# Transformer blocks with mixed attention and streamed split-precision weights

A Trainium2 kernel in Tile, and a series of changes to it. Each change is traced through the code, then its result is given.

The kernel runs a block with three mixing branches and an MLP, then two further layers, on 256 tokens of width 1024. Weights stream from DRAM through `raw` tiles into `whi`/`wlo` pairs, and TensorE forms most products from high and low float32r parts in PSUM tiles of tags `acc`, `aux` and `bank`. Attention heads and some transposes and loads are Python generators in `sides`; each `tick()` resumes every one of them once, in list order, between groups of weight matmuls. ScalarE and VectorE evict PSUM and split results into high and low parts. Data dependences and the slots of each tag order the engines.

## The inputs

The reference program's inputs, by name, type and shape:

~~~text
x: float32 [1, 256, 1024]
mem: float32 [1, 256, 1024]
g_mix: float32 [1, 1024]
g_mem: float32 [1, 1024]
w_in: float32 [1, 1024, 10240]
conv_w: float32 [1, 3, 1024]
w_conv_out: float32 [1, 1024, 1024]
w_sb_out: float32 [1, 1024, 1024]
q_norm_g: float32 [1, 256]
k_norm_g: float32 [1, 256]
w_mem_kv: float32 [1, 1024, 2048]
w_x_out: float32 [1, 1024, 1024]
w_out: float32 [1, 1024, 1024]
g_mlp: float32 [1, 1024]
w_up: float32 [1, 1024, 4096]
w_down: float32 [1, 4096, 1024]
w_in_2: float32 [2, 1024, 3592]
w_out_2: float32 [2, 1024, 1024]
w_ff1_2: float32 [2, 1024, 4096]
w_ff2_2: float32 [2, 4096, 1024]
ln1_g_2: float32 [2, 1024]
ln1_b_2: float32 [2, 1024]
ln2_g_2: float32 [2, 1024]
ln2_b_2: float32 [2, 1024]
b_forget_2: float32 [2, 8]
ret_gn_g_2: float32 [2, 4, 128]
~~~

## The kernel

This version passes the check below. Parts that the changes do not touch are left out, as marked.

~~~python
from contextlib import ExitStack
import numpy as np
import concourse.bass as bass
import concourse.tile as tile
from concourse import mybir
from concourse._compat import with_exitstack
F32 = mybir.dt.float32
F32R = mybir.dt.float32r
BF16 = mybir.dt.bfloat16
AF = mybir.ActivationFunctionType
ALU = mybir.AluOpType
AX = mybir.AxisListType
D = 1024
S = 256
DFF = 4096
NB = 5
RB = 5
WMAX = 2112
EPS = 1e-6
LN_EPS = 1e-5
ALPHA = 4.0 ** 0.25
EXPLN = "natural_log_exp_and_others"
SIGM = "sigmoid_and_others"
SILU = "silu_and_others"
# ... lines 25 to 65 left out
def build_plan():
    plan = []
    def wa(key, w, l, c0, n=256):
        plan.append((key, w, l, 0, 8, c0, n))
    def wb(key, w, l, c0, k0):
        plan.append((key, w, l, 128 * k0, 4, c0, 512))
    def mlp(tag, wu, wd, l):
        for n in range(2):
            for j in range(2):
                wb((tag, "up", n, j), wu, l, 512 * n, 4 * j)
        for g in range(2, 8):
            for c in (2 * g, 2 * g + 1):
                wa((tag, "up", c), wu, l, 256 * c)
            for n in range(2):
                wb((tag, "dn", g - 2, n), wd, l, 512 * n, 4 * (g - 2))
        for n in range(2):
            for g in (6, 7):
                wb((tag, "dn", g, n), wd, l, 512 * n, 4 * g)
# ... lines 84 to 86 left out
    for i in range(4):
# ... lines 88 to 91 left out
        wa(("cb", i), "w_in", 0, 1024 + 256 * i)
    def wbb(key, w, c0):
        for j in range(2):
            wb((*key, j), w, 0, c0, 4 * j)
# ... lines 96 to 130 left out
def pack_weights(inputs):
    plan = build_plan()
    flat = np.empty(sum(128 * k * n for _, _, _, _, k, _, n in plan), np.float32)
    o = 0
    for _, w, l, r0, k, c0, n in plan:
        for h in range(2):
            r = r0 + 64 * k * h
            m = 64 * k * n
            flat[o:o + m].reshape(128, k // 2, n)[:] = (
                inputs[w][l, r:r + 64 * k, c0:c0 + n].reshape(k // 2, 128, n).transpose(1, 0, 2))
            o += m
    return flat
class Stream:
    def __init__(self, nc, raw_pool, w_pool, flat):
        self.nc, self.raw_pool, self.w_pool, self.flat = nc, raw_pool, w_pool, flat
        self.plan = [(p[0], p[4], p[6]) for p in build_plan()]
        self.dma_i = self.split_i = self.used = self.freed = self.off = 0
        self.raws, self.tiles = {}, {}
        self.main = []
        self.extra = None
        self.extra_used = -1
    def lend(self, pool, last):
        self.extra = (pool, [p[0] for p in self.plan].index(last))
        self.extra_used = -1
    def slot(self, c):
        if self.extra is not None and c <= self.extra[1] and self.extra_used < self.freed:
            return 2
        return 1 if len(self.main) < NB or self.main[-NB] < self.freed else 0
    def room(self):
        c, h = divmod(self.split_i, 2)
        return c < len(self.plan) and (h == 1 or self.slot(c) > 0)
    def load(self, upto=RB):
        while self.dma_i < min(2 * len(self.plan), self.split_i + upto):
            _, k, n = self.plan[self.dma_i // 2]
            m = k * n // 2
            r = self.raw_pool.tile([128, WMAX // 2], F32, tag="raw", name="raw")[:, :m]
            self.nc.sync.dma_start(r, self.flat[self.off:self.off + 128 * m].rearrange("(p m) -> p m", p=128))
            self.off += 128 * m
            self.raws[self.dma_i] = r
            self.dma_i += 1
    def piece(self):
# ... lines 172 to 174 left out
        if h == 0:
# ... lines 176 to 180 left out
            self.tiles[c] = tuple(p.tile([128, WMAX], F32R, tag=t, name=t) for t in ("whi", "wlo"))
# ... lines 182 to 187 left out
    def pump(self, n):
        if self.split_i // 2 - self.used < 3:
            n += 1
        for _ in range(n):
            if self.room():
                self.piece()
    def get(self, key):
        c = self.used
        assert self.plan[c][0] == key, (self.plan[c][0], key)
        while self.split_i < 2 * (c + 1):
            assert self.room()
            self.piece()
        self.used += 1
        _, k, n = self.plan[c]
        return tuple(t[:, :k * n].rearrange("p (k n) -> p k n", n=n) for t in self.tiles.pop(c))
    def free(self, n=1):
        self.freed += n
@with_exitstack
def block_kernel(ctx: ExitStack, tc: tile.TileContext, a: dict, out: bass.AP, upto=None, dbg=None):
    nc = tc.nc
    ctx.enter_context(tc.manual_schedule())
    def pool(stack, name, bufs=1, side="left", space=None):
        kw = {} if space is None else {"space": space}
        return stack.enter_context(tc.tile_pool(name=name, bufs=bufs, side=side, reuse_waits="tile", **kw))
# ... lines 212 to 220 left out
    def acc():
        return accp.tile([128, 512], F32, tag="acc", name="acc")
    def psum_mode(banks):
        psum.close()
        cur_ps[0] = (pool(psum, "aux", 4 // banks, space=bass.MemoryType.PSUM), banks)
    def aux():
        assert cur_ps[0][1] == 2
        return cur_ps[0][0].tile([128, 1024], F32, tag="aux", name="aux")
    def bank():
        assert cur_ps[0][1] == 1
        return cur_ps[0][0].tile([128, 512], F32, tag="bank", name="bank")
    psum_mode(2)
    W = Stream(nc, rp, wp, a["wpack"])
    sides = []
    def tick(n=1):
        for g in list(sides):
            if next(g, "end") == "end":
                sides.remove(g)
        W.pump(n)
    def start_side(g, now=True):
        if now:
            if next(g, "end") == "end":
                return
        sides.append(g)
    def finish(gens):
        while any(g in sides for g in gens):
            tick(0)
    def drain_sides():
        while sides:
            tick(0)
    cur_set = [None]
    def act_set(name):
        if cur_set[0] != name:
            nc.scalar.preload_act_table_set(name)
            cur_set[0] = name
    def tt(o, x, y, op):
        nc.vector.tensor_tensor(o, x, y, op=op)
    def stt(o, x, s, y, op0, op1):
        nc.vector.scalar_tensor_tensor(out=o, in0=x, scalar=s, in1=y, op0=op0, op1=op1)
    def split(hi, lo, src):
        nc.scalar.copy(hi, src)
        tt(lo, src, hi.bitcast(F32), ALU.subtract)
    def split_scaled(hi, lo, src, s):
        nc.scalar.mul(hi, src, s)
        stt(lo, src, s, hi.bitcast(F32), ALU.mult, ALU.subtract)
    def mm3(o, lh, ll, rh, rl, first, last):
        nc.tensor.matmul(o, lhsT=lh, rhs=rh, start=first, stop=False, skip_group_check=True)
        nc.tensor.matmul(o, lhsT=lh, rhs=rl, start=False, stop=False, skip_group_check=True)
        nc.tensor.matmul(o, lhsT=ll, rhs=rh, start=False, stop=last, skip_group_check=True)
    def heads(o, q, k):
        hs = [slice(64 * h, 64 * h + 64) for h in range(2)]
        for i, (a, b) in enumerate(((0, 0), (0, 1), (1, 0))):
            for h in range(2):
                nc.tensor.matmul(o[:, h, :], lhsT=q[a][hs[h]], rhs=k[b][hs[h]], start=i == 0, stop=i == 2,
                                 skip_group_check=True)
    def mm(o, l, r, first=True, last=True):
        nc.tensor.matmul(o, lhsT=l, rhs=r, start=first, stop=last, skip_group_check=True)
    def unit_a(o, w, nt, x):
        for k in range(8):
            ns = slice(nt * 128, nt * 128 + 128)
            mm3(o, w[0][:, k, ns], w[1][:, k, ns], x[0][:, k, :], x[1][:, k, :], k == 0, k == 7)
    def unit_b(o, w, t, x, k0=0, first=True, last=True):
        nk = w[0].shape[1]
        ts = slice(t * 128, t * 128 + 128)
        for k in range(nk):
            mm3(o, x[0][:, k0 + k, ts], x[1][:, k0 + k, ts], w[0][:, k, :], w[1][:, k, :],
                first and k == 0, last and k == nk - 1)
    def stream_w(key, x, evict):
        w = W.get(key)
        for nt in range(2):
            p = acc()
            ns = slice(nt * 128, nt * 128 + 128)
            for k in range(8):
                wide = lambda: mm(p.rearrange("p (s t) -> p s t", s=2), w[0][:, k, ns], x[2][:, k], k == 0, k == 7)
                if k < 7:
                    wide()
                mm(p[:, 0:S], w[1][:, k, ns], x[0][:, k, :], False, False)
                if k == 7:
                    wide()
            if nt:
                W.free()
            evict(nt, p.rearrange("p (s t) -> p t s", s=2))
            if not nt:
                tick()
    def stream_a(key, x):
        w = W.get(key)
        p = acc()
        pv = p.rearrange("p (n t) -> p n t", n=2)
        unit_a(pv[:, 0, :], w, 0, x)
        tick()
        unit_a(pv[:, 1, :], w, 1, x)
        W.free()
        return pv
    def stream_b(key, x, evict=None):
        p = [acc(), acc()]
        for j in range(2):
            w = W.get((*key, j))
            for t in range(2):
                unit_b(p[t], w, t, x, 4 * j, j == 0, j == 1)
                if t:
                    W.free()
                if j and evict is not None:
                    evict(t, p[t])
                if not (j and t):
                    tick()
        return p
    xt = ap.tile([128, 2, D], F32, tag="tok8", name="x")
    act_set(EXPLN)
    st0 = ExitStack()
    ph0 = pool(st0, "ph0", side="right")
    xsrc = a["x"][0].rearrange("(t p) d -> p t d", p=128)
    for h in range(2):
        (nc.sync, nc.scalar)[h].dma_start(xt[:, 0, 512 * h:512 * h + 512], xsrc[:, 0, 512 * h:512 * h + 512])
    gmix = ph0.tile([128, D], F32, name="gmix")
    nc.sync.dma_start(gmix, a["g_mix"][0].partition_broadcast(128))
    ident = kp.tile([128, 128], F32, name="ident")
# ... lines 337 to 340 left out
    mh = kp.tile([128, 4], F32, name="mh")
    nc.gpsimd.memset(mh, -0.5)
    wz = ph0.tile([128, 512], BF16, name="wz")
    nc.vector.memset(wz, 0.0)
    warm = acc()
    for _ in range(13):
        nc.tensor.matmul(warm, lhsT=wz[:, 0:128], rhs=wz, start=True, stop=True)
    def rstd_of(o, ss, n, scale, eps):
        v = sm.tile([128, 4], F32, tag="v", name="v")
        nc.vector.tensor_scalar(v[:, :n], ss, scale, eps, op0=ALU.mult, op1=ALU.add)
        nc.gpsimd.tensor_tensor(o, v[:, :n], mh[:, :n], op=ALU.pow)
    def transposes(o, src, n):
        for k in range(n):
            nc.tensor.transpose(o[:, k * 128:(k + 1) * 128], src[:, k * 128:(k + 1) * 128], ident)
    def to_T(src, xT, t):
        ts = slice(t * 128, t * 128 + 128)
        for h in range(2):
            p = acc()
            transposes(p, src[:, 512 * h:512 * h + 512], 4)
            ks = slice(4 * h, 4 * h + 4)
            split(xT[0][:, ks, ts], xT[1][:, ks, ts], p.rearrange("p (k t) -> p k t", k=4))
    def rms_tok(src, gb, dst):
        ss = sm.tile([128, 1], F32, tag="ss", name="ss")
        rs = sm.tile([128, 1], F32, tag="rs", name="rs")
        nc.scalar.activation(dst, src, AF.Square, accum_out=ss)
        rstd_of(rs, ss, 1, 1.0 / D, EPS)
        stt(dst, src, rs, gb, ALU.mult, ALU.mult)
    def new_xT():
        xT = ap.tile([128, 8, 2, S], F32R, tag="xT", name="xT")
        return xT[:, :, 0, :], xT[:, :, 1, :], xT
    hT = new_xT()
    ht = [ph0.tile([128, D], F32, name=f"ht{t}") for t in range(2)]
    ss = sm.tile([128, 2], F32, tag="ss2", name="ss2")
    rs = sm.tile([128, 1], F32, tag="rs", name="rs")
    for h in range(2):
        hs = slice(512 * h, 512 * h + 512)
        nc.scalar.activation(ht[0][:, hs], xt[:, 0, hs], AF.Square, accum_out=ss[:, h:h + 1])
    tt(ss[:, 0:1], ss[:, 0:1], ss[:, 1:2], ALU.add)
    rstd_of(rs, ss[:, 0:1], 1, 1.0 / D, EPS)
    for h in range(2):
        hs = slice(512 * h, 512 * h + 512)
        stt(ht[0][:, hs], xt[:, 0, hs], rs, gmix[:, hs], ALU.mult, ALU.mult)
    W.pump(0)
    to_T(ht[0], hT, 0)
    W.pump(0)
    def h_side():
        rms_tok(xt[:, 1, :], gmix, ht[1])
        yield
        yield
        to_T(ht[1], hT, 1)
        st0.close()
    start_side(h_side())
    yst = ExitStack()
    yp = pool(yst, "ycur")
    mp = pool(yst, "merged")
    def ycur(name):
        return (yp.tile([128, 8, S], F32R, tag="yh", name=name + "h", bufs=2),
                yp.tile([128, 8, S], F32R, tag="yl", name=name + "l", bufs=2))
    v = None
    for n in range(2):
        ws = [W.get(("sv", n, j)) for j in range(2)]
        pp = [acc(), acc()]
        for t, j in ((0, 0), (0, 1), (1, 0), (1, 1)) if n == 0 else ((0, 0), (1, 0), (0, 1), (1, 1)):
            unit_b(pp[t], ws[j], t, hT, 4 * j, j == 0, j == 1)
            if t == 1:
                W.free()
            tick()
            if j == 1:
                if v is None:
                    finish(sides)
                    v = ap.tile([128, 2, D], F32, tag="tok8", name="v")
# ... lines 412 to 414 left out
    smask = sp.tile([128, 768], F32, name="smask")
    dmask = sp.tile([128, 128], F32, name="dmask")
    nc.gpsimd.dma_start(smask, a["c1"][:, 128:896])
    nc.gpsimd.dma_start(dmask, a["c1"][:, 896:1024])
    cw = sp.tile([128, 8, 3], F32, name="cw")
    nc.gpsimd.dma_start(cw, a["conv_w"])
    qs = tuple(sp.tile([128, 2, S], F32R, name=f"q{i}") for i in range(2))
    kb = tuple(sp.tile([128, 2, S], F32R, name=f"kb{i}") for i in range(2))
    u = sp.tile([128, 2, S + 2], F32, name="u")
# ... lines 424 to 426 left out
    def sb_pair(g, nt, delay, gap):
# ... lines 428 to 432 left out
        e = sp.tile([128, 768], F32, tag="e", name="e")
        r = sp.tile([128, 768], F32, tag="r", name="r", bufs=2)
# ... lines 435 to 454 left out
        pt = sp.tile([128, 2, 384], F32, tag="pt", name="pt")
# ... lines 456 to 460 left out
        for h in range(2):
            c = (2 * pair + h) * 64
            oo = o[64 * h:64 * h + 64, 0:256]
            mm(oo, v[:, 0, c:c + 64], pt[:, h, 128:384], True, False)
            mm(oo[:, 128:256], v[:, 1, c:c + 64], pt[:, h, 0:128], False, True)
        split(osb[0][:, pair, :], osb[1][:, pair, :], o[:, 0:256])
    for i in range(4):
        p = stream_a(("sq", i), hT)
        split_scaled(qs[0], qs[1], p, 0.125)
        tick()
        p = stream_a(("sk", i), hT)
        split(kb[0], kb[1], p)
        tick()
        sides.append(sb_pair(i, 0, 2, 3))
        sides.append(sb_pair(i, 1, 6, 4))
        p = stream_a(("ch", i), hT)
        chs = sp.tile([128, 2, S], F32, tag="chs", name="chs")
        nc.scalar.copy(chs, p)
        tick()
        p = stream_a(("cc", i), hT)
        tt(u[:, :, 2:], p, chs, ALU.mult)
        cv = sp.tile([128, 2, S], F32, tag="cv", name="cv")
        for nt in range(2):
            ct = 2 * i + nt
            nc.vector.tensor_scalar(cv[:, nt, :], u[:, nt, 0:S], cw[:, ct, 0:1], None, op0=ALU.mult)
            stt(cv[:, nt, :], u[:, nt, 1:S + 1], cw[:, ct, 1:2], cv[:, nt, :], ALU.mult, ALU.add)
            stt(cv[:, nt, :], u[:, nt, 2:S + 2], cw[:, ct, 2:3], cv[:, nt, :], ALU.mult, ALU.add)
        tick()
        p = stream_a(("cb", i), hT)
        tt(cv, p, cv, ALU.mult)
        split(yc[0][:, 2 * i:2 * i + 2, :], yc[1][:, 2 * i:2 * i + 2, :], cv)
        tick()
    merged = mp.tile([128, 2, D], F32, name="merged")
    def gate(b, n, dst):
        def evict(t, p):
            act_set(SIGM)
            nc.scalar.activation(dst[:, t, :], p, AF.Sigmoid)
        stream_b(("gate", b, n), hT, evict)
        tick()
    gst = ExitStack()
    gp = pool(gst, "gate")
    for n in range(2):
        sg = gp.tile([128, 2, 512], F32, tag="sg", name="sg")
        gate(0, n, sg)
        stream_b(("wy", 0, n), yc,
                 lambda t, p: tt(merged[:, t, 512 * n:512 * n + 512], p, sg[:, t, :], ALU.mult))
        tick()
    drain_sides()
    st1.close()
    st3 = ExitStack()
    mtp = pool(st3, "memld", side="right")
    memT = ycur("memT")
    def mem_side():
        gm = mtp.tile([128, D], F32, name="gmem")
        nc.sync.dma_start(gm, a["g_mem"][0].partition_broadcast(128))
        mt = [mtp.tile([128, D], F32, name=f"mem{t}") for t in range(2)]
# ... lines 517 to 520 left out
        mn = [mtp.tile([128, D], F32, name=f"mn{t}") for t in range(2)]
# ... lines 522 to 524 left out
        yield
        for t in range(2):
            to_T(mn[t], memT, t)
            yield
    start_side(mem_side())
    for n in range(2):
        ns = slice(512 * n, 512 * n + 512)
        sg = gp.tile([128, 2, 512], F32, tag="sg", name="sg")
        gate(1, n, sg)
        def evict(t, p):
            tt(sg[:, t, :], p, sg[:, t, :], ALU.mult)
            tt(merged[:, t, ns], merged[:, t, ns], sg[:, t, :], ALU.add)
        stream_b(("wy", 1, n), osb, evict)
        tick()
    drain_sides()
    st3.close()
    st2 = ExitStack()
    xp = pool(st2, "xattn", side="right")
    gq = xp.tile([128, S], F32, name="gq")
    gk = xp.tile([128, S], F32, name="gk")
    nc.gpsimd.dma_start(gq, a["q_norm_g"][0].partition_broadcast(128))
    nc.gpsimd.dma_start(gk, a["k_norm_g"][0].partition_broadcast(128))
    ox = ycur("ox")
    def qk_prep(p, g, tag):
        n = [xp.tile([128, 2, S], F32, tag="n" + tag, name="n" + tag, bufs=2) for _ in range(2)]
        ss = sm.tile([128, 4], F32, tag="xss", name="xss")
        rs = sm.tile([128, 4], F32, tag="xrs", name="xrs")
        at = [(t, c, slice(S * c, S * c + S)) for t in range(2) for c in range(2)]
        for i, (t, c, cs) in enumerate(at):
            nc.scalar.activation(n[c][:, t, :], p[t][:, cs], AF.Square, accum_out=ss[:, i:i + 1])
        rstd_of(rs, ss, 4, 1.0 / S, EPS)
        for i, (t, c, cs) in enumerate(at):
            stt(n[c][:, t, :], p[t][:, cs], rs[:, i:i + 1], g, ALU.mult, ALU.mult)
        return n
    def qk_T(n, tag):
        pT = aux()
        for d in range(2):
            for t in range(2):
                nc.tensor.transpose(pT[:, 256 * d + 128 * t:256 * d + 128 * t + 128], n[:, t, 128 * d:128 * d + 128], ident)
        r = tuple(xp.tile([128, 2, S], F32R, tag=f"T{tag}{i}", name=f"T{tag}{i}") for i in range(2))
        split(r[0], r[1], pT[:, 0:512].rearrange("p (d t) -> p d t", d=2))
        return r
    def x_head(h, box):
        c = h % 2
        yield
        yield
        while c and "s0" not in box:
            yield
        kT = qk_T(box["kn"][c], "k")
        while "qn" not in box:
            yield
        qn = box["qn"][c]
        yield
        if c == 0:
            yield
        qT = qk_T(qn, "q")
        yield
        s = aux()[:, 0:512].rearrange("p (q k) -> p q k", q=2)
        for q in range(2):
            qsl = slice(128 * q, 128 * q + 128)
            for d in range(2):
                mm3(s[:, q, :], qT[0][:, d, qsl], qT[1][:, d, qsl], kT[0][:, d, :], kT[1][:, d, :], d == 0, d == 1)
        box[f"s{c}"] = True
        mx = sm.tile([128, 2], F32, tag="mx", name="mx")
        nc.vector.tensor_reduce(mx, s, AX.X, ALU.max)
        nc.vector.tensor_scalar(mx, mx, -0.0625, None, op0=ALU.mult)
        yield
        e = xp.tile([128, 2, S], F32, tag="nk", name="e", bufs=2)
        su = sm.tile([128, 2], F32, tag="su", name="su")
        act_set(EXPLN)
        for q in range(2):
            nc.scalar.activation(e[:, q, :], s[:, q, :], AF.Exp, scale=0.0625, bias=mx[:, q:q + 1],
                                 accum_out=su[:, q:q + 1])
        nc.vector.reciprocal(su, su)
        for q in range(2):
            nc.vector.tensor_scalar(e[:, q, :], e[:, q, :], su[:, q:q + 1], None, op0=ALU.mult)
        yield
        yield
        pT = aux()
        for kk in range(2):
            for q in range(2):
                nc.tensor.transpose(pT[:, 256 * kk + 128 * q:256 * kk + 128 * q + 128], e[:, q, 128 * kk:128 * kk + 128], ident)
        P = tuple(xp.tile([128, 2, S], F32R, tag=f"P{i}", name=f"P{i}") for i in range(2))
        split(P[0], P[1], pT[:, 0:512].rearrange("p (d t) -> p d t", d=2))
        yield
        while "v" not in box:
            yield
        yield
        vv = [x[:, :, S * c:S * c + S] for x in box["v"]]
        o = aux()[:, 0:512].rearrange("p (d q) -> p d q", d=2)
        for d in range(2):
            ds = slice(128 * d, 128 * d + 128)
            for m in range(2):
                mm3(o[:, d, :], vv[0][:, m, ds], vv[1][:, m, ds], P[0][:, m, :], P[1][:, m, :], m == 0, m == 1)
        split(ox[0][:, 2 * h:2 * h + 2, :], ox[1][:, 2 * h:2 * h + 2, :], o)
    for h in range(2):
        box = {}
        p = stream_b(("xk", h), memT)
        box["kn"] = qk_prep(p, gk, "k")
        sides.extend(x_head(2 * h + c, box) for c in range(2))
        tick()
        p = stream_b(("xq", h), hT)
        box["qn"] = qk_prep(p, gq, "q")
        tick()
        p = stream_b(("xv", h), memT)
        vv = tuple(xp.tile([128, 2, 512], F32R, tag=f"v{i}", name=f"v{i}") for i in range(2))
        for t in range(2):
            split(vv[0][:, t, :], vv[1][:, t, :], p[t])
        box["v"] = vv
        tick()
    gst.close()
    g2 = pool(yst, "g2").tile([128, 2, D], F32, name="g2")
    for n in range(2):
        gate(2, n, g2[:, :, 512 * n:512 * n + 512])
    drain_sides()
    st2.close()
    st4 = ExitStack()
    np1 = pool(st4, "nrm1", side="right")
    x1 = ap.tile([128, 2, D], F32, tag="tok8", name="x1")
    for t in range(2):
        nc.sync.dma_start(x1[:, t, :], xsrc[:, t, :])
    gmlp = np1.tile([128, D], F32, name="gmlp")
    nc.sync.dma_start(gmlp, a["g_mlp"][0].partition_broadcast(128))
    mT = ycur("mT")
    def proj_quad(chunks, x, half, before=None, orders=((0, 1, 2, 3), (0, 1, 2, 3))):
        ws = [(W.get(key), n, j) for key, n, j in chunks]
        for t in range(2):
            pp = [bank(), bank()]
            seen = set()
            for i, c in enumerate(orders[t]):
                w, n, j = ws[c]
                if before is not None and i == 2 and t == 0:
                    before()
                unit_b(pp[n], w, t, x, 4 * j, n not in seen, n in seen)
                if t == 1:
                    W.free()
                if n in seen:
                    half(t, n, pp[n])
                seen.add(n)
                tick(1)
    def rms_half(t, n, bank, xtok, gb, dst, xT, cell):
        ns = slice(512 * n, 512 * n + 512)
        if n == 0:
            cell[t] = sm.tile([128, 2], F32, tag="ss2", name="ss2")
        tt(xtok[:, t, ns], bank, xtok[:, t, ns], ALU.add)
        nc.scalar.activation(dst[:, ns], xtok[:, t, ns], AF.Square, accum_out=cell[t][:, n:n + 1])
        if n == 1:
            ss = sm.tile([128, 1], F32, tag="ss", name="ss")
            rs = sm.tile([128, 1], F32, tag="rs", name="rs")
            tt(ss, cell[t][:, 0:1], cell[t][:, 1:2], ALU.add)
            rstd_of(rs, ss, 1, 1.0 / D, EPS)
            stt(dst, xtok[:, t, :], rs, gb, ALU.mult, ALU.mult)
            sides.append(late_T(dst, xT, t))
    def late_T(src, xT, t):
        for _ in range(3):
            yield
        to_T(src, xT, t)
    def merge_half(t, n, bank):
        ns = slice(512 * n, 512 * n + 512)
        tt(g2[:, t, ns], bank, g2[:, t, ns], ALU.mult)
        tt(merged[:, t, ns], merged[:, t, ns], g2[:, t, ns], ALU.add)
        sides.append(late_half(t, n))
    def late_half(t, n):
        yield
        p = acc()
        transposes(p, merged[:, t, 512 * n:512 * n + 512], 4)
        ks, ts = slice(4 * n, 4 * n + 4), slice(128 * t, 128 * t + 128)
        split(mT[0][:, ks, ts], mT[1][:, ks, ts], p.rearrange("p (k t) -> p k t", k=4))
    h2T = new_xT()
    h2 = [np1.tile([128, D], F32, name=f"h2_{t}") for t in range(2)]
    cell = {}
    psum_mode(1)
    proj_quad([(("wy", 2, n, j), n, j) for n in range(2) for j in range(2)], ox, merge_half)
    proj_quad([(("wo", n, j), n, j) for n in range(2) for j in range(2)], mT,
              lambda t, n, bank: rms_half(t, n, bank, x1, gmlp, h2[t], h2T, cell), lambda: finish(list(sides)))
    yst.close()
    def mlp(tag, xT, half, on_start):
        st = ExitStack()
        tmp = lambda: hp.tile([128, D], F32, tag="r", name="r", bufs=2)
        hp = pool(st, "mlp" + str(tag))
        W.lend(pool(st, "wts" + str(tag)), (tag, "dn", 7, 1))
        hid = {}
        def new_hid(g):
            hid[g] = tuple(hp.tile([128, 4, S], F32R, tag=f"hid{i}", name=f"hid{i}", bufs=3) for i in range(2))
        def relu2(dst, src):
            nc.scalar.activation(dst, src, AF.Relu)
            nc.scalar.activation(dst, dst, AF.Square)
        def tok_side(t, r):
            yield
            yield
            yield
            ts = slice(t * 128, t * 128 + 128)
            for g in range(2):
                p = acc()
                transposes(p, r[:, 512 * g:512 * g + 512], 4)
                split(hid[g][0][:, :, ts], hid[g][1][:, :, ts], p.rearrange("p (k t) -> p k t", k=4))
        ws = [(n, j, W.get((tag, "up", n, j))) for n in range(2) for j in range(2)]
        new_hid(0)
        new_hid(1)
        for t in range(2):
            p = [bank(), bank()]
            r = hp.tile([128, D], F32, tag="r", name="r", bufs=2)
            for n, j, w in ws:
                unit_b(p[n], w, t, xT, 4 * j, j == 0, j == 1)
                if t == 1:
                    W.free()
                if j:
                    relu2(r[:, 512 * n:512 * n + 512], p[n])
                    if n:
                        sides.append(tok_side(t, r))
                tick(1)
            if t == 0:
                on_start(st)
        pd = None
        def down(g, n, t, w):
            unit_b(pd[t][n], w, t, hid[g], 0, g == 0, g == 7)
        for g in range(2, 8):
            new_hid(g)
            for cc in range(2):
                r = hp.tile([128, D], F32, tag="r", name="r", bufs=2)
                rv = r[:, 0:512].rearrange("p (n t) -> p n t", n=2)
                stream_w((tag, "up", 2 * g + cc), xT,
                         lambda nt, h: nc.vector.tensor_reduce(rv[:, nt, :], h, AX.X, ALU.add))
                relu2(rv, rv)
                split(hid[g][0][:, 2 * cc:2 * cc + 2, :], hid[g][1][:, 2 * cc:2 * cc + 2, :], rv)
                tick()
            if pd is None:
                pd = [[bank(), bank()] for _ in range(2)]
            for n in range(2):
                w = W.get((tag, "dn", g - 2, n))
                for t in range(2):
                    down(g - 2, n, t, w)
                    if t == 1:
                        W.free()
                    tick()
        ws = [(W.get((tag, "dn", g, n)), g, n) for n in range(2) for g in (6, 7)]
        for t in range(2):
            for w, g, n in ws:
                down(g, n, t, w)
                if t == 1:
                    W.free()
                if g == 7:
                    half(t, n, pd[t][n], tmp)
                tick(1)
        W.extra = None
        st.close()
    x2T = [None]
    def res_half(t, n, bank, tmp):
        if x2T[0] is None:
            x2T[0] = new_xT()
        ns = slice(512 * n, 512 * n + 512)
        tt(x1[:, t, ns], bank, x1[:, t, ns], ALU.add)
        if n == 1:
            sides.append(late_T(x1[:, t, :], x2T[0], t))
    b2 = ExitStack()
    selst = ExitStack()
    c2s = {}
    def open_b2(st):
        st4.close()
        cp = pool(b2, "c2", side="right")
        for nm, sh, dt in (("cst", [128, C2W], F32), ("sel", [128, 8, 128], F32R), ("chl", [128, S], F32R),
                           ("gnp", [128, 2, 4], F32)):
            c2s[nm] = cp.tile(sh, dt, name=nm)
        selr = pool(selst, "selr", side="right").tile([128, 8, 128], F32, name="selr")
        nc.gpsimd.dma_start(selr, a["sel"])
        nc.gpsimd.dma_start(c2s["cst"], a["c2"])
        nc.gpsimd.dma_start(c2s["gnp"], a["ret_gn_g_2"])
        nc.vector.memset(c2s["chl"].bitcast(F32), 0.0)
        sides.append(sel_side(selr))
    def sel_side(selr):
        for _ in range(6):
            yield
        nc.scalar.copy(c2s["sel"], selr)
        selst.close()
    mlp("m0", h2T, res_half, open_b2)
    if upto == 1:
        drain_sides()
        for t in range(2):
            nc.sync.dma_start(out[0, t * 128:(t + 1) * 128, :], x1[:, t, :])
        b2.close()
        return
    sel, chl, gnp = c2s["sel"], c2s["chl"], c2s["gnp"]
    def cc_(n):
        return c2s["cst"][:, C2[n][0]:C2[n][1]]
    def ln_half(t, n, bank, xtok, gb, bb, xT, cell, tmp, fin=None):
        ns = slice(512 * n, 512 * n + 512)
        if n == 0:
            cell[t] = sm.tile([128, 2], F32, tag="lsum", name="lsum")
        nc.vector.scalar_tensor_tensor(out=xtok[:, t, ns], in0=xtok[:, t, ns], scalar=ALPHA, in1=bank, op0=ALU.mult,
                                       op1=ALU.add, accum_out=cell[t][:, n:n + 1])
        if n == 0:
            return
        nm = sm.tile([128, 1], F32, tag="nm", name="nm")
        ss = sm.tile([128, 1], F32, tag="ss", name="ss")
        rs = sm.tile([128, 1], F32, tag="rs", name="rs")
        nc.vector.tensor_scalar(nm, cell[t][:, 0:1], cell[t][:, 1:2], -1.0 / D, op0=ALU.add, op1=ALU.mult)
        sq, z = tmp(), tmp()
        nc.scalar.activation(sq, xtok[:, t, :], AF.Square, bias=nm, accum_out=ss)
        stt(z, xtok[:, t, :], nm, gb, ALU.add, ALU.mult)
        rstd_of(rs, ss, 1, 1.0 / D, LN_EPS)
        for h in range(2):
            hs = slice(512 * h, 512 * h + 512)
            stt(xtok[:, t, hs], z[:, hs], rs, bb[:, hs], ALU.mult, ALU.add)
            if fin is not None:
                fin(t, hs)
        if fin is None:
            sides.append(late_T(xtok[:, t, :], xT, t))
    xtok = x1
    xT = x2T[0]
    for l in range(2):
        st = ExitStack()
        p2 = pool(st, f"mix{l}")
        def T(shape, dt, tag, bufs=1):
            return p2.tile(shape, dt, tag=tag, name=tag, bufs=bufs)
        bf = T([128, 8], F32, "bf")
        nc.gpsimd.dma_start(bf, a["b_forget_2"][l].partition_broadcast(128))
        mix = (T([128, 8, S], F32R, "mixh"), T([128, 8, S], F32R, "mixl"))
        qr = T([128, 2, 512], F32, "ta")
        kr = T([128, 2, 512], F32, "tb")
        fy = T([128, 2, 8], F32, "fy")
        def rotary(dst, src, t):
            nh = src.shape[1] // 128
            x4 = src.rearrange("p (h c d) -> p h c d", h=nh, c=2)
            cos = cc_("cos")[:, 64 * t:64 * t + 64]
            sin = cc_("sin")[:, 128 * t:128 * t + 128].rearrange("p (c d) -> p c d", c=2)
            tmp = T([128, 512], F32, "on", 2)[:, 0:128 * nh]
            d4 = dst.rearrange("p (h c d) -> p h c d", h=nh, c=2)
            t4 = tmp.rearrange("p (h c d) -> p h c d", h=nh, c=2)
            tt(d4, x4, cos.unsqueeze(1).unsqueeze(1).to_broadcast([128, nh, 2, 64]), ALU.mult)
            tt(t4, x4[:, :, ::-1, :], sin.unsqueeze(1).to_broadcast([128, nh, 2, 64]), ALU.mult)
            tt(dst, dst, tmp, ALU.add)
# ... lines 856 to 886 left out
        def csum_side():
            yield
            yield
            p = acc()
            mm(p[0:8, 0:256], fa[:, 0, :], cc_("tri"), True, False)
            mm(p[0:8, 128:256], fa[:, 1, :], cc_("tri")[:, 0:128], False, True)
            for r in (0, 64):
                nc.scalar.copy(chl[r:r + 8, :], p[0:8, 0:256])
                tt(chl[r + 32:r + 40, :], p[0:8, 0:256], chl[0:8, :].bitcast(F32), ALU.subtract)
# ... lines 896 to 922 left out
        fqs = tuple(fp.tile([128, 2, S], F32R, name=f"fq{i}") for i in range(2))
        fkb = tuple(fp.tile([128, 2, S], F32R, name=f"fk{i}") for i in range(2))
        fv = [None]
        fox = []
        def fox_pair(g, nt, z_at, e_at, t_at, pv_at):
# ... lines 928 to 940 left out
            mx = sm.tile([128, 4], F32, tag="fmx", name="fmx")
# ... lines 942 to 947 left out
            e = fp.tile([128, 2, 384], F32, tag="fe", name="fe")
            su = sm.tile([128, 4], F32, tag="fsu", name="fsu")
# ... lines 950 to 964 left out
            pt = fp.tile([128, 2, 384], F32, tag="fpt", name="fpt", bufs=2)
# ... lines 966 to 976 left out
        for i in range(2):
# ... lines 978 to 985 left out
            sides.extend(fox[-2:])
        def val(key, dst):
            pp = [acc(), acc()]
            for j in range(2):
                w = W.get((l, key, j))
                for t in range(2):
                    unit_b(pp[t], w, t, xT, 4 * j, j == 0, j == 1)
                    if t:
                        W.free()
                    if j:
                        nc.scalar.copy(dst[:, t, :], pp[t])
                    tick()
# ... lines 998 to 1002 left out
        def ret_side():
# ... lines 1004 to 1018 left out
            for t in range(2):
                p = ps[t]
                bst = sm.tile([128, 4, 6], F32, tag="gst", name="gst")
                mv = sm.tile([128, 4, 2], F32, tag="gmv", name="gmv")
                rs = sm.tile([128, 4], F32, tag="grs", name="grs")
# ... lines 1024 to 1064 left out
        def mix_half(t, n, bank):
            if nT[0] is None:
                nT[0] = new_xT()
            ln_half(t, n, bank, xtok, gb, bb, nT[0], cellm,
                    lambda: lp.tile([128, D], F32, tag="tmp", name="tmp", bufs=2))
# ... lines 1070 to 1074 left out
        gb = lp.tile([128, D], F32, name="gb")
        bb = lp.tile([128, D], F32, name="bb")
# ... lines 1077 to 1082 left out
        def on_start(s2):
            q = pool(s2, f"lnp{l}")
            gb2[0] = q.tile([128, D], F32, name="gb2")
            gb2[1] = q.tile([128, D], F32, name="bb2")
            nc.gpsimd.dma_start(gb2[0], a["ln2_g_2"][l].partition_broadcast(128))
            nc.gpsimd.dma_start(gb2[1], a["ln2_b_2"][l].partition_broadcast(128))
        nT2 = [None]
        def mlp_half(t, n, bank, tmp):
            if lastl:
                ln_half(t, n, bank, xtok, gb2[0], gb2[1], None, cellf, tmp,
                        lambda t, hs: nc.sync.dma_start(out[0, t * 128:(t + 1) * 128, hs], xtok[:, t, hs]))
                return
            if nT2[0] is None:
                nT2[0] = new_xT()
            ln_half(t, n, bank, xtok, gb2[0], gb2[1], nT2[0], cellf, tmp)
# ... lines 1098 to 1103 left out
_SMALL = ["x", "mem", "g_mix", "g_mem", "q_norm_g", "k_norm_g", "g_mlp", "ln1_g_2", "ln1_b_2", "ln2_g_2", "ln2_b_2",
          "b_forget_2"]
def lay_out(inputs):
    inputs = {n: np.asarray(v) for n, v in inputs.items()}
    arrays = {n: np.ascontiguousarray(inputs[n]) for n in _SMALL}
    arrays["conv_w"] = np.ascontiguousarray(inputs["conv_w"][0].reshape(3, 8, 128).transpose(2, 1, 0))
    arrays["ret_gn_g_2"] = np.ascontiguousarray(inputs["ret_gn_g_2"].transpose(2, 0, 1))
    arrays["c1"], arrays["c2"], arrays["sel"] = make_consts()
    arrays["wpack"] = pack_weights(inputs)
    return arrays
def kernel(**inputs):
# ... lines 1115 to 1118 left out
    for name, arr in lay_out(inputs).items():
        arrays[f"in_{name}_dram"] = arr
        args[name] = nc.dram_tensor(f"in_{name}_dram", arr.shape, mybir.dt.from_np(arr.dtype), kind="ExternalInput").ap()
    out = nc.dram_tensor("out_0_dram", (1, S, D), F32, kind="ExternalOutput").ap()
# ... lines 1123 to 1127 left out
~~~

## The check

Each version is built for the chip and then run in the instruction-level simulator with its race detector on. The run must end, and the outputs must be finite and agree with the reference within bounds. A version can fail by a data race (a PSUM bank conflict among them), a semaphore race, a deadlock, NaN or inf, wrong values, a read of memory that it has not written, or a refusal by the build. The simulator fills memory that was never written with NaN and refuses most reads of bytes that still belong to an earlier tile. Tile gives a tile its slot at its first write; tiles of one tag take their slots in the order in which the code first writes them, while other ready work may be reordered; a deadlock over slots is found when the kernel is built.

## Change 1, to the kernel above

~~~diff
--- before.py
+++ after.py
@@ -285,23 +285,6 @@
         for k in range(nk):
             mm3(o, x[0][:, k0 + k, ts], x[1][:, k0 + k, ts], w[0][:, k, :], w[1][:, k, :],
                 first and k == 0, last and k == nk - 1)
-    def stream_w(key, x, evict):
-        w = W.get(key)
-        for nt in range(2):
-            p = acc()
-            ns = slice(nt * 128, nt * 128 + 128)
-            for k in range(8):
-                wide = lambda: mm(p.rearrange("p (s t) -> p s t", s=2), w[0][:, k, ns], x[2][:, k], k == 0, k == 7)
-                if k < 7:
-                    wide()
-                mm(p[:, 0:S], w[1][:, k, ns], x[0][:, k, :], False, False)
-                if k == 7:
-                    wide()
-            if nt:
-                W.free()
-            evict(nt, p.rearrange("p (s t) -> p t s", s=2))
-            if not nt:
-                tick()
     def stream_a(key, x):
         w = W.get(key)
         p = acc()
@@ -366,8 +349,7 @@
         rstd_of(rs, ss, 1, 1.0 / D, EPS)
         stt(dst, src, rs, gb, ALU.mult, ALU.mult)
     def new_xT():
-        xT = ap.tile([128, 8, 2, S], F32R, tag="xT", name="xT")
-        return xT[:, :, 0, :], xT[:, :, 1, :], xT
+        return (ap.tile([128, 8, S], F32R, tag="xTh", name="xTh"), ap.tile([128, 8, S], F32R, tag="xTl", name="xTl"))
     hT = new_xT()
     ht = [ph0.tile([128, D], F32, name=f"ht{t}") for t in range(2)]
     ss = sm.tile([128, 2], F32, tag="ss2", name="ss2")
@@ -578,6 +560,7 @@
         if c == 0:
             yield
         qT = qk_T(qn, "q")
+        yield
         yield
         s = aux()[:, 0:512].rearrange("p (q k) -> p q k", q=2)
         for q in range(2):
@@ -741,11 +724,10 @@
         for g in range(2, 8):
             new_hid(g)
             for cc in range(2):
+                p = stream_a((tag, "up", 2 * g + cc), xT)
                 r = hp.tile([128, D], F32, tag="r", name="r", bufs=2)
                 rv = r[:, 0:512].rearrange("p (n t) -> p n t", n=2)
-                stream_w((tag, "up", 2 * g + cc), xT,
-                         lambda nt, h: nc.vector.tensor_reduce(rv[:, nt, :], h, AX.X, ALU.add))
-                relu2(rv, rv)
+                relu2(rv, p)
                 split(hid[g][0][:, 2 * cc:2 * cc + 2, :], hid[g][1][:, 2 * cc:2 * cc + 2, :], rv)
                 tick()
             if pd is None:
~~~

The change deletes `stream_w`, runs the MLP up-projection of `g` 2 to 7 through `stream_a`, splits the `xT` tile into `xTh` and `xTl`, and adds one `yield` after `qk_T(qn, "q")` in `x_head`. Two things are to be checked: whether each `e` under tag `nk` gets its slot without waiting on a transpose queued behind its own readers, and whether `relu2(rv, p)` reads both finished halves of the `acc` bank.

`qk_prep(p, gk, "k")` writes two `nk` tiles per `h`, and `x_head` writes `e` under the same tag with `bufs=2`. Count ticks from the one after the first `sides.extend`: the keys of `h = 1` are prepared between ticks 12 and 13. With the added `yield`, head 0 sets `s0` at tick 9. Head 1 then runs `qk_T` on its key at 9, builds `qT` at 10, idles at 11, computes `s` at 12 and writes `e` at 13, behind two new `nk` tiles that hold both slots.

The first new tile is released by head 2's `qk_T` at tick 15, the second by head 3 later still. At tick 15 head 1, earlier in `sides`, transposes `e` into `pT = aux()`. Tag `aux` is first written in code order, so head 2's transposes wait for head 1's, those wait for `e`, and `e` waits for head 2's slot. The circle is closed.

`relu2(rv, p)` follows both `unit_a` calls; the second start clears bits, not data, so that place holds.

Verdict: it deadlocks.

Result: the version deadlocked.

~~~text
DeadlockException: Deadlock detected!
Tile e_3009 (needed by I-3011, InstActivation from kernel.py::579) is waiting for a slot of tag 'nk' of pool 'xattn' (bufs=2); all of that tag's slots are held by nk_2994, nk_2995.
Tile raw_3020 (needed by I-3021, InstDMACopy from kernel.py::167) is waiting for a slot of tag 'raw' (without tag= or offset=, a tile's tag is its name) of pool 'raw' (bufs=5); all of that tag's slots are held by raw_2837, raw_2886, raw_2921, raw_2939, raw_2980.
If the tiles on a line above must be live at the same time, raise bufs= for their tag or give some of them another tag.
  line 1105, in kernel: with tile.TileContext(nc) as tc:
~~~

## Change 2, to the kernel above

~~~diff
--- before.py
+++ after.py
@@ -366,8 +366,7 @@
         rstd_of(rs, ss, 1, 1.0 / D, EPS)
         stt(dst, src, rs, gb, ALU.mult, ALU.mult)
     def new_xT():
-        xT = ap.tile([128, 8, 2, S], F32R, tag="xT", name="xT")
-        return xT[:, :, 0, :], xT[:, :, 1, :], xT
+        return (ap.tile([128, 8, S], F32R, tag="xTh", name="xTh"), ap.tile([128, 8, S], F32R, tag="xTl", name="xTl"))
     hT = new_xT()
     ht = [ph0.tile([128, D], F32, name=f"ht{t}") for t in range(2)]
     ss = sm.tile([128, 2], F32, tag="ss2", name="ss2")
@@ -492,18 +491,19 @@
         tick()
     merged = mp.tile([128, 2, D], F32, name="merged")
     def gate(b, n, dst):
-        def evict(t, p):
-            act_set(SIGM)
-            nc.scalar.activation(dst[:, t, :], p, AF.Sigmoid)
-        stream_b(("gate", b, n), hT, evict)
+        p = stream_b(("gate", b, n), hT)
+        act_set(SIGM)
+        for t in range(2):
+            nc.scalar.activation(dst[:, t, :], p[t], AF.Sigmoid)
         tick()
     gst = ExitStack()
     gp = pool(gst, "gate")
     for n in range(2):
         sg = gp.tile([128, 2, 512], F32, tag="sg", name="sg")
         gate(0, n, sg)
-        stream_b(("wy", 0, n), yc,
-                 lambda t, p: tt(merged[:, t, 512 * n:512 * n + 512], p, sg[:, t, :], ALU.mult))
+        p = stream_b(("wy", 0, n), yc)
+        for t in range(2):
+            tt(merged[:, t, 512 * n:512 * n + 512], p[t], sg[:, t, :], ALU.mult)
         tick()
     drain_sides()
     st1.close()
@@ -531,10 +531,10 @@
         ns = slice(512 * n, 512 * n + 512)
         sg = gp.tile([128, 2, 512], F32, tag="sg", name="sg")
         gate(1, n, sg)
-        def evict(t, p):
-            tt(sg[:, t, :], p, sg[:, t, :], ALU.mult)
+        p = stream_b(("wy", 1, n), osb)
+        for t in range(2):
+            tt(sg[:, t, :], p[t], sg[:, t, :], ALU.mult)
             tt(merged[:, t, ns], merged[:, t, ns], sg[:, t, :], ALU.add)
-        stream_b(("wy", 1, n), osb, evict)
         tick()
     drain_sides()
     st3.close()
@@ -609,7 +609,6 @@
         yield
         while "v" not in box:
             yield
-        yield
         vv = [x[:, :, S * c:S * c + S] for x in box["v"]]
         o = aux()[:, 0:512].rearrange("p (d q) -> p d q", d=2)
         for d in range(2):
@@ -695,8 +694,9 @@
     cell = {}
     psum_mode(1)
     proj_quad([(("wy", 2, n, j), n, j) for n in range(2) for j in range(2)], ox, merge_half)
+    finish(sides)
     proj_quad([(("wo", n, j), n, j) for n in range(2) for j in range(2)], mT,
-              lambda t, n, bank: rms_half(t, n, bank, x1, gmlp, h2[t], h2T, cell), lambda: finish(list(sides)))
+              lambda t, n, bank: rms_half(t, n, bank, x1, gmlp, h2[t], h2T, cell))
     yst.close()
     def mlp(tag, xT, half, on_start):
         st = ExitStack()
@@ -741,11 +741,10 @@
         for g in range(2, 8):
             new_hid(g)
             for cc in range(2):
+                p = stream_a((tag, "up", 2 * g + cc), xT)
                 r = hp.tile([128, D], F32, tag="r", name="r", bufs=2)
                 rv = r[:, 0:512].rearrange("p (n t) -> p n t", n=2)
-                stream_w((tag, "up", 2 * g + cc), xT,
-                         lambda nt, h: nc.vector.tensor_reduce(rv[:, nt, :], h, AX.X, ALU.add))
-                relu2(rv, rv)
+                relu2(rv, p)
                 split(hid[g][0][:, 2 * cc:2 * cc + 2, :], hid[g][1][:, 2 * cc:2 * cc + 2, :], rv)
                 tick()
             if pd is None:
~~~

The change moves evictions after `stream_b`, runs `finish(sides)` before the `wo` `proj_quad`, drops a `yield` in `x_head`, splits `xT`, and uses `stream_a` for the up-projection of `g` 2 to 7. Two things are to be checked: whether side generators ticked inside `stream_b` can get `acc` slots while `p[0]` awaits eviction, and whether every `late_half` write of `mT` precedes the `wo` matmuls that read it.

`stream_b` makes four `unit_b` calls and ticks after the first three. The old `evict` ran only at `j == 1`, so the second tick already resumed sides with both banks unevicted; the third now finds those same two held. `to_T` fills one `acc` tile with four transposes and splits it before asking for the next, and `sb_pair` splits `o` straight after its matmuls. Those releases do not depend on the pair's eviction. `x_head` takes its PSUM tiles from `aux()` alone, and the dropped `yield` moves its `o` one tick earlier, still behind the `while "v" not in box` test. `act_set(SIGM)` now follows all three ticks, and no generator runs between it and the two sigmoids.

`merge_half` appends four `late_half` generators, each with one `yield`. Over the eight ticks of the first `proj_quad`, three of them write `mT` at ticks 3, 5 and 7; the one for `t = 1, n = 1` is resumed once, at tick 8, and stops at its `yield`. `finish(sides)` tests the list against itself, so it ticks until the list is empty, which runs that last write. All eight `k` blocks for both `t` are then written before the `wo` matmuls read them.

Verdict: it passes the check.

Result: the version passed the check.

## Change 3, on top of change 2

This one passes the check and is taken as given; later changes start from it.

~~~diff
--- before.py
+++ after.py
@@ -285,23 +285,6 @@
         for k in range(nk):
             mm3(o, x[0][:, k0 + k, ts], x[1][:, k0 + k, ts], w[0][:, k, :], w[1][:, k, :],
                 first and k == 0, last and k == nk - 1)
-    def stream_w(key, x, evict):
-        w = W.get(key)
-        for nt in range(2):
-            p = acc()
-            ns = slice(nt * 128, nt * 128 + 128)
-            for k in range(8):
-                wide = lambda: mm(p.rearrange("p (s t) -> p s t", s=2), w[0][:, k, ns], x[2][:, k], k == 0, k == 7)
-                if k < 7:
-                    wide()
-                mm(p[:, 0:S], w[1][:, k, ns], x[0][:, k, :], False, False)
-                if k == 7:
-                    wide()
-            if nt:
-                W.free()
-            evict(nt, p.rearrange("p (s t) -> p t s", s=2))
-            if not nt:
-                tick()
     def stream_a(key, x):
         w = W.get(key)
         p = acc()
@@ -311,7 +294,7 @@
         unit_a(pv[:, 1, :], w, 1, x)
         W.free()
         return pv
-    def stream_b(key, x, evict=None):
+    def stream_b(key, x):
         p = [acc(), acc()]
         for j in range(2):
             w = W.get((*key, j))
@@ -319,8 +302,6 @@
                 unit_b(p[t], w, t, x, 4 * j, j == 0, j == 1)
                 if t:
                     W.free()
-                if j and evict is not None:
-                    evict(t, p[t])
                 if not (j and t):
                     tick()
         return p
@@ -780,10 +761,13 @@
     c2s = {}
     def open_b2(st):
         st4.close()
-        cp = pool(b2, "c2", side="right")
-        for nm, sh, dt in (("cst", [128, C2W], F32), ("sel", [128, 8, 128], F32R), ("chl", [128, S], F32R),
-                           ("gnp", [128, 2, 4], F32)):
-            c2s[nm] = cp.tile(sh, dt, name=nm)
+        cp = pool(b2, "c2", 4, side="right")
+        for nm, sh, dt in (("sel", [128, 8, 128], F32R), ("chl", [128, S], F32R), ("cst", [128, C2W], F32),
+                           ("gnp", [128, 2, 4], F32), ("pad3", [128, 36], F32)):
+            c2s[nm] = cp.tile(sh, dt, name=nm, bufs=1)
+        for nm, sh in (("bf", [128, 8]), ("fy", [128, 2, 8]), ("fa", [128, 2, 8])):
+            c2s[nm] = cp.tile(sh, F32, name=nm, bufs=1)
+        c2s["small"] = cp
         selr = pool(selst, "selr", side="right").tile([128, 8, 128], F32, name="selr")
         nc.gpsimd.dma_start(selr, a["sel"])
         nc.gpsimd.dma_start(c2s["cst"], a["c2"])
@@ -808,12 +792,12 @@
     def ln_half(t, n, bank, xtok, gb, bb, xT, cell, tmp, fin=None):
         ns = slice(512 * n, 512 * n + 512)
         if n == 0:
-            cell[t] = sm.tile([128, 2], F32, tag="lsum", name="lsum")
+            cell[t] = c2s["small"].tile([128, 2], F32, tag="lsum", name="lsum")
         nc.vector.scalar_tensor_tensor(out=xtok[:, t, ns], in0=xtok[:, t, ns], scalar=ALPHA, in1=bank, op0=ALU.mult,
                                        op1=ALU.add, accum_out=cell[t][:, n:n + 1])
         if n == 0:
             return
-        nm = sm.tile([128, 1], F32, tag="nm", name="nm")
+        nm = c2s["small"].tile([128, 1], F32, tag="nm", name="nm")
         ss = sm.tile([128, 1], F32, tag="ss", name="ss")
         rs = sm.tile([128, 1], F32, tag="rs", name="rs")
         nc.vector.tensor_scalar(nm, cell[t][:, 0:1], cell[t][:, 1:2], -1.0 / D, op0=ALU.add, op1=ALU.mult)
~~~

## Change 4, on top of change 3

~~~diff
--- before.py
+++ after.py
@@ -761,13 +761,10 @@
     c2s = {}
     def open_b2(st):
         st4.close()
-        cp = pool(b2, "c2", 4, side="right")
-        for nm, sh, dt in (("sel", [128, 8, 128], F32R), ("chl", [128, S], F32R), ("cst", [128, C2W], F32),
-                           ("gnp", [128, 2, 4], F32), ("pad3", [128, 36], F32)):
-            c2s[nm] = cp.tile(sh, dt, name=nm, bufs=1)
-        for nm, sh in (("bf", [128, 8]), ("fy", [128, 2, 8]), ("fa", [128, 2, 8])):
-            c2s[nm] = cp.tile(sh, F32, name=nm, bufs=1)
-        c2s["small"] = cp
+        cp = pool(b2, "c2", side="right")
+        for nm, sh, dt in (("cst", [128, C2W], F32), ("sel", [128, 8, 128], F32R), ("chl", [128, S], F32R),
+                           ("gnp", [128, 2, 4], F32)):
+            c2s[nm] = cp.tile(sh, dt, name=nm)
         selr = pool(selst, "selr", side="right").tile([128, 8, 128], F32, name="selr")
         nc.gpsimd.dma_start(selr, a["sel"])
         nc.gpsimd.dma_start(c2s["cst"], a["c2"])
@@ -792,12 +789,12 @@
     def ln_half(t, n, bank, xtok, gb, bb, xT, cell, tmp, fin=None):
         ns = slice(512 * n, 512 * n + 512)
         if n == 0:
-            cell[t] = c2s["small"].tile([128, 2], F32, tag="lsum", name="lsum")
+            cell[t] = sm.tile([128, 2], F32, tag="lsum", name="lsum")
         nc.vector.scalar_tensor_tensor(out=xtok[:, t, ns], in0=xtok[:, t, ns], scalar=ALPHA, in1=bank, op0=ALU.mult,
                                        op1=ALU.add, accum_out=cell[t][:, n:n + 1])
         if n == 0:
             return
-        nm = c2s["small"].tile([128, 1], F32, tag="nm", name="nm")
+        nm = sm.tile([128, 1], F32, tag="nm", name="nm")
         ss = sm.tile([128, 1], F32, tag="ss", name="ss")
         rs = sm.tile([128, 1], F32, tag="rs", name="rs")
         nc.vector.tensor_scalar(nm, cell[t][:, 0:1], cell[t][:, 1:2], -1.0 / D, op0=ALU.add, op1=ALU.mult)
~~~

The change restores the single-buffered `c2` pool with only `cst`, `sel`, `chl` and `gnp`, and allocates `lsum` and `nm` from `sm` again. Two things are to be checked: whether `sm` has enough `lsum` slots for both `cell[t]` tiles to stay live until `nm` is computed, and whether no remaining code uses `c2s["small"]` or the removed `pad3`, `bf`, `fy` and `fa` entries.

`mlp` ends with `for t in range(2)` outermost and calls `half(t, n, pd[t][n], tmp)` for `n = 0` and then `n = 1`; `proj_quad` also keeps `t` outermost. In `ln_half`, `n == 0` allocates `cell[t]` and accumulates into column 0, and `n == 1` accumulates into column 1. The `tensor_scalar` into `nm` reads both columns in that same call. It is the last reader of `cell[0]`, and it stands ahead of the first write of `cell[1]`. The two tiles therefore need not be live together, and one `lsum` slot of `sm` would suffice. The readers of `nm`, the `Square` bias and the `stt` into `z`, also stand in the call that writes it.

The two `c2s["small"].tile` calls are the lines replaced by `sm.tile`. The remaining printed lookups are `c2s["cst"]` in `cc_`, `c2s["sel"]` in `sel_side`, the DMAs and memset of `open_b2`, and `sel, chl, gnp = c2s["sel"], c2s["chl"], c2s["gnp"]`. All four keys are still created. `bf` and `fy` come from `T(...)`. The kernel at the top creates just these four keys and passes, and changes 3 and 4 add no lookup of `pad3`, `bf`, `fy` or `fa`, so the lines left out do not read the removed entries either.

Verdict: it passes the check.

Result: the version passed the check.
